# A change to a kernel

A Trainium2 kernel in raw Bass. Each change is traced through the code before it is run; then its result is given, and at the end why.

## The inputs

From the reference program:

~~~python
D_MODEL = 1024
BATCH = 1
SEQ = 1024
DEPTH = 1
D_MIX = D_MODEL
D_POOL = D_MIX // 2
POOL_WINDOWS = (2, 4, 8, 16)
N_POOL_GROUPS = len(POOL_WINDOWS)
POOL_GROUP = D_POOL // N_POOL_GROUPS
HEAD_DIM = 64
D_ATTN = D_MIX - D_POOL
N_HEADS = D_ATTN // HEAD_DIM
N_KV_HEADS = 2
GQA_GROUP = N_HEADS // N_KV_HEADS
D_KV = N_KV_HEADS * HEAD_DIM
WINDOW = 128
BLOCK = 128
IN_WIDTHS = (D_POOL, D_POOL, D_ATTN, D_KV, D_KV, D_ATTN)
D_IN = sum(IN_WIDTHS)
EPS = 1e-6
NEG_INF = -1e30
CHUNK = 64
Q_BLOCK = 128
H_FOX = 8
H_CHK = 8
W_FOX = H_FOX * HEAD_DIM
W_CHK = H_CHK * HEAD_DIM
LEFT_CHUNKS = 8
MAX_REL = 128
N_REL = 2 * MAX_REL + 1
N_BRANCH = 2
D_FF = 4 * D_MODEL
NEG = -1e30
N_IN = 3 * W_FOX + H_FOX + 3 * W_CHK + N_BRANCH * D_MODEL
SPLITS = tuple(np.cumsum([W_FOX, W_FOX, W_FOX, H_FOX, W_CHK, W_CHK, W_CHK]).tolist())
_drawn_inputs = setup_inputs
def setup_inputs(seed=0):
    out = dict(first_inputs(seed))
    for name, value in second_inputs(seed + 1).items():
        if name != "x":
            out[name + "_2"] = value
    return out
def setup_inputs(seed=0):
    import zlib
    import numpy as np
    out = dict(_drawn_inputs(seed))
    spreads = {}
    factors = {'attn_sinks': 5.432,
     'norm1_2': 8.0,
     'rel_bias_2': 3.264,
     'norm2_2': 3.597,
     'final_norm_2': 2.673}
    for name, (base, spread) in spreads.items():
        noise = np.random.default_rng([zlib.crc32(name.encode()), seed]).standard_normal(out[name].shape)
        drawn = base * np.exp(spread * noise) if base else spread * noise
        out[name] = __import__('jax').numpy.asarray(drawn.astype(out[name].dtype))
    for name, factor in factors.items():
        out[name] = (out[name] * factor).astype(out[name].dtype)
    return out
~~~

## The kernel

This version passes the check below. Parts that the changes do not touch are left out, as marked.

~~~python
import concourse.bass as bass
from concourse import mybir
from contextlib import ExitStack
F32 = mybir.dt.float32
F32R = mybir.dt.float32r
ALU = mybir.AluOpType
ACT = mybir.ActivationFunctionType
EPS = 1e-6
NEG = -1e30
BIG = 3.0e38
H = 512
ROUNDS = 6
# ... lines 13 to 17 left out
        self.stream, self.value, self.cost, self.emit, self.after = stream, value, cost, emit, after
# ... lines 19 to 21 left out
class Stream:
    def __init__(self, plan, engine, name, urgency, unit=1, slack=0):
        self.engine, self.name, self.urgency, self.unit = engine, name, urgency, unit
# ... lines 25 to 27 left out
        plan.streams.append(self)
    def __call__(self, cost, emit, *after):
        flat, todo = [], list(after)
        while todo:
            a = todo.pop(0)
            if isinstance(a, (list, tuple)):
                todo = list(a) + todo
            elif a is not None:
                flat.append(a)
        s = Step(self, self.unit * (len(self.steps) + 1), cost, emit, flat)
        self.steps.append(s)
        return s
class Plan:
# ... lines 41 to 55 left out
    def backward(self, queues, end):
        users = {}
        last = {}
        for e, q in queues.items():
            for i, s in enumerate(q):
                users.setdefault(s, [])
                if i + 1 < len(q) and e == "tensor":
                    users[s].append((q[i + 1], 0))
                elif s.value < s.stream.unit * len(s.stream.steps):
                    users[s].append((s.stream.steps[s.value // s.stream.unit], 0))
                for d in s.after:
                    users.setdefault(d, []).append((s, delay(d.stream.engine, e) + s.stream.slack))
# ... lines 68 to 70 left out
    def forward(self, ranked):
# ... lines 72 to 74 left out
        at = {s.name: 0 for s in self.streams}
# ... lines 76 to 80 left out
        while left:
            best = None
            for e, streams in by.items():
                mine = None
                for s in streams:
                    i = at[s.name]
# ... lines 87 to 101 left out
            if best is None:
                stuck = [(s.name, at[s.name], [(d.stream.name, d.value) for d in s.steps[at[s.name]].after
                                               if d.done is None])
                         for s in self.streams if at[s.name] < len(s.steps)]
                raise ValueError("no step can begin: %r" % stuck[:12])
# ... lines 107 to 117 left out
            at[s.name] += 1
            queues[e].append(st)
# ... lines 120 to 129 left out
def delay(source, sink):
    return 260 if sink == "tensor" else 200 if source == "tensor" or source == sink else 140
class Ring:
    def __init__(self, n):
        self.n, self.next, self.users = n, 0, [[] for _ in range(n)]
# ... lines 135 to 137 left out
        old, self.users[i] = self.users[i], []
        return i, old
    def free(self, i, *steps):
        self.users[i] = [s for s in steps if s is not None]
# ... lines 142 to 145 left out
def act(n):
    return 95 + 0.83 * n
# ... lines 148 to 155 left out
def two_block_kernel(nc, xt, w1, wo1, w2, wfa, wba, wbb, wo2, wup, wdn, poolw, vec, alibi, relb,
# ... lines 157 to 166 left out
    with ExitStack() as scope:
# ... lines 168 to 170 left out
        def region(*groups):
# ... lines 172 to 183 left out
            holds.append(size)
# ... lines 185 to 208 left out
        vt = sb(scope, "vt", [128, H])
# ... lines 210 to 219 left out
        region([("PTa", [128, 2, 2, H], F32R), ("rsb", [128, 2, H], F32)],
# ... lines 221 to 223 left out
               [("nb", [128, 2, 1024], F32), ("os", [128, 2, 256], F32), ("fat", [128, 8, 24], F32),
                ("cq", [128, 8, 8], F32), ("LL", [128, 8, 8], F32), ("triu", [128, 128], F32)])
        tg = sb(scope, "tg", [128, 2, H])
        T = named
        xa, C, y, xb, xe = T["xa"], T["C"], T["y"], T["xb"], T["xe"]
        acc, hb = T["acc"], T["hb"]
        def ps(name):
            return scope.enter_context(nc.psum_tensor(name, [128, H], F32))
        S = [ps("S%d" % i) for i in range(2)]
# ... lines 233 to 250 left out
        a_ev = Stream(P, "scalar", "act_evac", 3)
# ... lines 252 to 276 left out
        on_pool = [False]
        def split(src, dst_hi, dst_lo, waits, *loads_after, rows=1):
# ... lines 279 to 281 left out
            hi = a_w(act(1024), lambda e: e.copy(dst_hi, Wr[:, r, :]), ld, waits)
            sub = g_w if on_pool[0] else v_w
            lo = sub(pool2(1024) if on_pool[0] else dve_shared(1024), lambda e: e.tensor_tensor(
# ... lines 285 to 291 left out
        def mm_group(out_ap, terms, waits, cost):
            n = len(terms)
            last = None
            for i in range(0, n, 4):
                part = terms[i:i + 4]
                def emit(e, part=part, i=i):
                    for j, (st, mv, _) in enumerate(part):
                        m = e.matmul(out_ap, st, mv, start=(i + j == 0), stop=(i + j == n - 1))
                    return m
                need = [s for t in part for s in t[2]]
                last = pe(cost * len(part), emit, waits if i == 0 else None, need)
# ... lines 303 to 312 left out
        k_order = list(range(8))
# ... lines 314 to 326 left out
        def run_jobs(order, evac, keep=()):
            for src, key, halves in order:
                job = kept.pop(key) if key in kept else weights(src)
                if key in keep:
                    kept[key] = job
                for half in halves:
                    d, t = proj(job, half)
                    w_ring.free(job[0], t)
                    for x in later:
                        x[0] -= 1
                    while later and later[0][0] <= 0:
                        later.pop(0)[1]()
                    f = evac(key, half, d, t)
                    if f:
                        later.append(list(f))
        def split_to(hi_ap, lo_ap, src, n, waits, after, pool_lo):
            hi = a_norm(act(n), lambda e: e.copy(hi_ap, src), after, waits)
# ... lines 344 to 351 left out
        z = g_n(500, lambda e: e.memset(vt[:, :], 0.0))
        for i in range(n_warm):
            warm = pe_warm(430 if i < 12 else 215, lambda e: e.matmul(S[0][:, 0:128], vt[:, 0:128], vt[:, 0:128], start=True, stop=True), z)
        vt_free = [warm]
# ... lines 356 to 367 left out
        def squares(half, k, src, ready, cs=every, add=None):
            part, x, n = acc[:, half, cs], src[:, half, k, cs], cs.stop - cs.start
            if k == 0:
                s = a_sq(act(n), lambda e: e.activation(part, x, ACT.Square), ready, acc_free[half])
            else:
                i, old = hb_ring.take()
                s = a_sq(act(n), lambda e: e.activation(hb[:, i, cs], x, ACT.Square), ready, old)
                s = (add or v_sq)((pool2 if add else dve_shared)(n), lambda e: e.tensor_tensor(
                    part, part, hb[:, i, cs], ALU.add), s, acc_free[half])
                hb_ring.free(i, s)
            acc_free[half] = [s]
        def rstd(half, cs=every, bank=PV, old=None, extra=None, alone=None):
# ... lines 380 to 382 left out
            def sums(e, src=acc[:, half, cs], at=0):
                for b in range(b0, b1):
                    m = e.matmul(bank[:, at + b:at + b + 1], src[:, (b - b0) * 128:(b - b0 + 1) * 128], ones[:, 0:1],
# ... lines 386 to 405 left out
        def to_h(half, k, src, gcol, rs, waits):
# ... lines 407 to 410 left out
            hi = a_norm(act(H), lambda e: e.copy(Hh[:, half, k, :], hb[:, i, :]), a, waits)
# ... lines 412 to 431 left out
        for half in range(2):
# ... lines 433 to 443 left out
            rsb_ready[half] = a_norm(act(H), lambda e, half=half: e.copy(rsb[:, half, :], PV[:, :]), rs)
# ... lines 445 to 453 left out
        def q_evac(QQ, half, d, t, waits):
            cs, bank = cols(half), DB[d]
            h0 = a_ev(act(H), lambda e: e.activation(QQ(0)[0:64, cs], bank[0:64, :], ACT.Copy, scale=0.125), t, waits)
            h1 = a_ev(act(H), lambda e: e.activation(QQ(1)[64:128, cs], bank[64:128, :], ACT.Copy, scale=0.125), t)
# ... lines 458 to 463 left out
        def k_evac(K, kset, half, d, t, waits):
            cs, bank = cols(half), DB[d]
            r = [slice(0, 64), slice(64, 128)]
            for h in range(2):
                hi = a_ev(act(H), lambda e, h=h: e.copy(K[r[h], h, 0, cs], bank[r[h], :]), t, waits)
            ends = [hi]
            for h in range(2):
                lo = v_ev(dve(H), lambda e, h=h: e.tensor_tensor(
                    K[r[h], h, 1, cs], bank[r[h], :], K[r[h], h, 0, cs].bitcast(F32), ALU.subtract), hi)
                ends.append(lo)
                ends.append(dma(d_k[kset][half][h], K[r[1 - h], h, :, cs].bitcast(F32), K[r[h], h, :, cs].bitcast(F32),
# ... lines 475 to 477 left out
        def v_copy(d, t, scale=None):
            if scale is not None:
                a = v_ev(dve(H), lambda e: e.tensor_tensor(vt[:, :], DB[d][:, :], rsb[:, scale, :], ALU.mult), t,
                         rsb_ready[scale], vt_free[0])
            else:
                a = a_ev(act(H), lambda e: e.copy(vt[:, :], DB[d][:, :]), t, vt_free[0])
            d_ring.free(d, a)
            return a
        def v_evac(V, half, ready, waits):
            d, old = d_ring.take()
            def tr(e):
                for b in range(4):
                    m = e.transpose(DB[d][:, b * 128:b * 128 + 128], vt[:, b * 128:b * 128 + 128], ident)
                return m
            t = pe(4 * 109, tr, ready, old)
            vt_free[0] = t
            src = DB[d][:, :].rearrange("p (b h c) -> p b h c", b=4, h=2)
            dst = V[:, :, half * 4:half * 4 + 4, :].rearrange("p h b c -> p b h c")
            hi = a_ev(act(H), lambda e: e.copy(dst[:, :, :, 0:64], src), t, waits)
# ... lines 497 to 546 left out
        def swa_back(row):
# ... lines 548 to 563 left out
            hi = a_pt(act(n), lambda e: e.copy(ph[:, lo_col:H], TB[ti][:, lo_col:H]), t, xold, norm1_end)
# ... lines 565 to 576 left out
            for hh in range(2):
                ct = C[hh * 64:hh * 64 + 64, half, 4 + qt, (b % 4) * 128:(b % 4) * 128 + 128]
                c = a_o(act(128), lambda e, hh=hh, ct=ct: e.copy(ct, PV[64:128, hh * 128:hh * 128 + 128]), p, norm1_end)
# ... lines 580 to 590 left out
        tg_ring = Ring(2)
        def silu2(d, t):
            i, old = tg_ring.take()
            a = a_ev(act(H), lambda e: e.activation(tg[:, i, :], DB[d][:, :], ACT.Tanh, scale=0.5), t, old)
            s = v_ev(dve(H), lambda e: e.scalar_tensor_tensor(tg[:, i, :], tg[:, i, :], 1.0, DB[d][:, :],
# ... lines 596 to 602 left out
        def ev1(key, half, d, t):
# ... lines 604 to 616 left out
            elif kind == "ag":
                s, st = silu2(d, t)
                ct = C[:, half, 4 + i, :]
                f = v_ev(dve_shared(H), lambda e: e.scalar_tensor_tensor(ct, ct, 0.5, tg[:, s, :], ALU.mult, ALU.mult),
                         st, o_done[i, half])
                tg_ring.free(s, f)
# ... lines 623 to 658 left out
        def pool_mix(g, half, s, st):
# ... lines 660 to 663 left out
                f = v_ev(dve(H), lambda e: e.scalar_tensor_tensor(
                    C[:, half, g, :], DB[m][:, :], sm[:, 8 + g:9 + g], tg[:, s, :], ALU.mult, ALU.mult),
                    mx, st, hsc, norm1_end)
                d_ring.free(m, f)
                tg_ring.free(s, f)
# ... lines 669 to 672 left out
        both = [0, 1]
# ... lines 674 to 676 left out
        def together(half, *jobs):
# ... lines 678 to 688 left out
            for (wh, wl, hi, lo, key), (d, old) in zip(jobs, banks_):
                f = ev1(key, half, d, t)
                if f:
                    later.append(list(f))
# ... lines 693 to 695 left out
        for (n, key), (wh, wl) in zip(first, places):
            resident.append((wh, wl, *split(w1[n], wh, wl, None), key))
# ... lines 698 to 700 left out
        on_pool[0] = True
        d_ring.n = 5
        d_ring.users += [list(s_ring.users[i]) for i in range(2)]
# ... lines 704 to 720 left out
        run_jobs(J([(10, ("q", 2), both)]), ev1)
        attention1(2)
        run_jobs(J([(11, ("q", 3), both)]), ev1)
        attention1(3)
        run_jobs(J([(14 + i, ("ag", i), both) for i in range(3)]), ev1)
# ... lines 726 to 728 left out
        on_pool[0] = False
# ... lines 730 to 732 left out
        run_jobs(J(pool_jobs + [(17, ("ag", 3), both)]), ev1)
# ... lines 734 to 741 left out
        for half in range(2):
            old = h_users[half]
            for i, k in enumerate(k_order):
                h_ready[half][k] = list(split_to(Hh[:, half, k, :], Hl[:, half, k, :], C[:, half, k, :], H,
                                                 old, c_done[half, k], i % 3 == 1))
        y_ready = {}
        def ev2(n, half, d, t):
            cp = a_ev(act(H), lambda e: e.copy(y[:, half, n, :], DB[d][:, :]), t, h_ready[half][n], h_ready[half][7], h_ready[half][k_order[4]])
# ... lines 750 to 752 left out
        def residual_and_norm(half):
            rs = rstd(half)
            xs = []
            for k in range(8):
# ... lines 757 to 760 left out
                xs.append(b)
# ... lines 762 to 770 left out
        for half in range(2):
            on_pool[0] = False
            run_jobs([(wo1[n], n, [half]) for n in range(8)], ev2)
# ... lines 774 to 779 left out
        fT = tg[0:16, :, :].rearrange("p a b -> p (a b)")
        cq, LL, triu = T["cq"], T["LL"], T["triu"]
        tri_ld = once("dma_triu", triu[:, :], consts[:, 320:448], 64, norm2_end)
        f_parts = {}
        def forget_weights():
            r, rold = raw_ring.take()
            w, wold = w_ring.take()
            ld = dma(d_w[r], Wr[:, r, 0:64], wfa, 32, rold)
            src = Wr[:, r, 0:64].rearrange("p (k c) -> p k c", k=8)
            dst = Wh[:, w, 0:128].rearrange("p (k c) -> p k c", k=8)
            hi = a_w(act(64), lambda e: e.copy(dst[:, :, 0:8], src), ld, wold)
            lo = v_w(dve(64), lambda e: e.tensor_tensor(dst[:, :, 8:16], src, dst[:, :, 0:8].bitcast(F32),
                                                        ALU.subtract), hi)
            raw_ring.free(r, hi, lo)
            return w, dst, lo
        def forget_proj(job, half):
            w, Wf, ready = job
            d, old = d_ring.take()
            terms = [(Wf[:, k, :], Hh[:, half, k, :], h_ready[half][k][0:1] + [ready]) for k in range(8)]
            terms += [(Wf[:, k, :], Hl[:, half, k, :], h_ready[half][k]) for k in range(8)]
            t = mm_group(DB[d][0:16, :], terms, old, 227)
            w_ring.free(w, t)
            h_users[half] = t
            c = a_ev(act(H), lambda e: e.copy(fT[:, half * H:half * H + H], DB[d][0:16, :]), t)
            d_ring.free(d, c)
            f_parts[half] = c
        def forget_cumulate():
            _, old = pv_ring.take()
            def tr(e):
                for b in range(8):
                    m = e.transpose(PV[:, b * 16:b * 16 + 16], fT[:, b * 128:b * 128 + 128], cst[0:16, 0:16])
                return m
            t = pe_norm(8 * 109, tr, f_parts[0], f_parts[1], old)
            tg_ring.free(0, t)
            tg_ring.free(1, t)
            ft = fat[:, :, 0:16]
            z, m_, a_ = fat[:, :, 16:24], fat[:, :, 0:8], fat[:, :, 8:16]
            cp = a_sq(act(128), lambda e: e.copy(ft, PV[:, 0:128].rearrange("p (b c) -> p b c", b=8)), t, norm2_end)
            v = v_res(80, lambda e: e.tensor_tensor(z, fat[:, :, 0:8], fat[:, :, 8:16], ALU.add), cp)
            v = v_res(80, lambda e: e.tensor_tensor(z, z, vc[:, FB:FB + 8].unsqueeze(1).broadcast_to([128, 8, 8]),
                                                   ALU.add), v)
            v = v_res(80, lambda e: e.tensor_scalar(m_, z, 0.0, None, ALU.min), v)
            v = v_res(80, lambda e: e.scalar_tensor_tensor(a_, z, 0.0, m_, ALU.max, ALU.subtract), v)
            a = a_sq(300, lambda e: e.activation(a_, a_, ACT.Exp, scale=-1.0), v)
            v = v_res(80, lambda e: e.tensor_scalar(a_, a_, 1.0, None, ALU.add), a)
            a = a_sq(1600, lambda e: e.activation(a_, a_, ACT.Ln), v)
            v = v_res(80, lambda e: e.tensor_tensor(LL[:, :, :], m_.rearrange("p b h -> p h b"),
                                                   a_.rearrange("p b h -> p h b"), ALU.subtract), a)
            L2 = LL[:, :, :].rearrange("p h b -> p (h b)")
            def cum(e):
                e.matmul(PV[:, 0:64], triu[:, :], L2, start=True, stop=True)
                return e.matmul(PV[:, 64:128], ones, L2, start=True, stop=True)
            t = pe_norm(900, cum, v, cp, tri_ld)
            a = a_sq(act(64), lambda e: e.copy(LL[:, :, :], PV[:, 64:128].rearrange("p (h b) -> p h b", h=8)), t)
            for b in range(1, 7):
                v = v_res(80, lambda e, b=b: e.tensor_tensor(LL[:, :, b], LL[:, :, b - 1], LL[:, :, b], ALU.add), a if b == 1 else v)
            c0 = v_res(100, lambda e: e.tensor_copy(cq[:, :, 0:1], PV[:, 0:64].rearrange("p (h b) -> p h b", h=8)[:, :, 0:1]), v)
            c1 = v_res(100, lambda e: e.tensor_tensor(cq[:, :, 1:8], PV[:, 0:64].rearrange("p (h b) -> p h b", h=8)[:, :, 1:8],
                                                     LL[:, :, 0:7], ALU.add), v)
            t = pe_norm(109, lambda e: e.transpose(PV[0:64, 128:256], cq[:, :, :].rearrange("p h b -> p (h b)"), ident), c1)
            a = a_sq(act(128), lambda e: e.activation(triu[0:64, :], PV[0:64, 128:256], ACT.Copy, scale=-1.0), t)
            pv_ring.free(0, a)
            s = dma(d_s[2], cd, triu[0:64, :], 32, a)
            return c1, s
        slot = []
        for par in range(2):
            slot.append({"QQ": T["QQ%d" % par], "K": T["K%d" % par], "V": T["V%d" % par]})
# ... lines 847 to 849 left out
        cstate = {}
        pair_end = {}
        o_spill = {}
        def head_bias(hd):
            s = hd % 2
            if hd < 8:
                ld = dma(d_nb[s], nb[:, s, :],
                         bass.AP(cd.tensor, hd * 1024, [[0, 128], [1, 1024]]), 512, nb_free[s], cstate["spill"])
# ... lines 858 to 865 left out
        def row_front(hd, qb, bias):
            par, hh = (hd // 2) % 2, hd % 2
            sl = slot[par]
# ... lines 869 to 876 left out
            if fox:
                ci = (hd * 8 + qb)
                cap = cq[:, :, :].rearrange("p h b -> p (h b)")[:, ci:ci + 1]
                bb = g_b(pool(nk), lambda e: e.tensor_scalar(buf, nb[:, s, 0:nk], 1.0, cap, ALU.mult, ALU.add),
                         bias, pold, cstate["cq"], x_end)
# ... lines 882 to 917 left out
        def pair_back(hd, j, rows):
            par, hh = (hd // 2) % 2, hd % 2
            sl = slot[par]
            q0, q1 = 2 * j, 2 * j + 1
            blocks = []
            for kb in range(rows[0]["k0"], q1 + 1):
                qs = [q for q, r in ((0, rows[0]), (1, rows[1])) if r["k0"] <= kb <= 2 * j + q]
                blocks.append((kb, qs))
            full = [b for b in blocks if len(b[1]) == 2]
            part = [b for b in blocks if len(b[1]) == 1]
            groups, cur, used = [], [], 0
            for b in full + part:
                if used + len(b[1]) > 4:
                    groups.append(cur)
                    cur, used = [], 0
                cur.append(b)
                used += len(b[1])
            groups.append(cur)
# ... lines 936 to 938 left out
            for gi, grp in enumerate(groups):
# ... lines 940 to 942 left out
                for kb, qs in grp:
                    lay.append((kb, qs, off))
# ... lines 945 to 955 left out
                hi = a_pt(act(off), lambda e, ph=ph, ti=ti, off=off: e.copy(ph, TB[ti][:, 0:off]), t, xold, x_end)
# ... lines 957 to 974 left out
            c = a_o(act(256), lambda e: e.copy(osb[0:64, oi, :], PV[64:128, 0:256]), pp, oold, x_end)
# ... lines 976 to 989 left out
        def ev3(key, half, d, t):
# ... lines 991 to 993 left out
                old = pool_end
            elif pr == 1:
                old = y_end if kind == "k" else y0_end
            else:
                old = pair_end[pr - 2]
            if kind == "q":
                st2["q", pr, half] = q_evac(lambda h: sl["QQ"][:, h, :], half, d, t, old)
            elif kind == "k":
                st2["k", pr, half] = k_evac(sl["K"], pr % 2, half, d, t, old)
            else:
                c = v_copy(d, t)
                def later():
                    st2["v", pr, half] = v_evac(sl["V"], half, c, old)
                return 1, later
# ... lines 1008 to 1021 stand in the diff
        gbv = lambda n, cs: gb_r[:, n, cs] if n < 1 else gb_x[:, n - 1, cs]
        def gate_place(i):
            return ma if i < 8 else gbv
        def gates(ids, waits=None):
            def ev(i, half, d, t):
                if waits is None:
                    s, old = tg_ring.take()
                    dst = tg[:, s, :]
                else:
                    dst, old = gate_place(i)(i % 8, cols(half)), waits
                a = a_ev(act(H), lambda e: e.activation(dst, DB[d][:, :], ACT.Tanh, scale=0.5), t, old)
                d_ring.free(d, a)
                if waits is None:
                    w = dma(d_g[s], gd[i, :, cols(half)], dst, 256, a)
                    tg_ring.free(s, w)
                    gate_end[i, half] = w
                    gate_spill[s] = w
                else:
                    gate_end[i, half] = a
            run_jobs([(w2[24 + i], i, both) for i in ids], ev)
# ... lines 1042 to 1049 stand in the diff
            n_spilled += windows[pr]
            if pr < 6:
                run_jobs(w2jobs(pr + 2, both), ev3)
        pass6, pass7 = pair_end[6], pair_end[7]
        oh, ol = T["oh"], T["ol"]
        o_ready = {}
        def load_o(which, src, waits):
            for i in range(4):
                o_ready[which, i] = split(src[i], oh[:, i, :], ol[:, i, :], waits, list(o_spill[which, i].values()))
        def branch(job, n2, half, which):
            w, hi, lo = job
            cs = cols(half)
            return product(w, hi, lo, 4, n2 * 4, lambda k: oh[:, k, cs], lambda k: ol[:, k, cs],
                           lambda k: list(o_ready[which, k]))
        g_t = Stream(P, "gpsimd", "pool_sums", 1)
# ... lines 1065 to 1067 left out
        gap = T["gap"][:, :, :].rearrange("p a h -> p (a h)")
        def raw_buf(r):
            return Wr[:, r, :] if r < 3 else gap
        def raw_job(src, n):
            r, old = raw4.take()
            return r, dma(d_w4[r], raw_buf(r)[:, 0:n], src, n // 2, old)
        def wslot(buf, i, kn):
            return buf[:, i // 2, (i % 2) * H:(i % 2) * H + kn * 128].rearrange("p (j f) -> p j f", j=kn)
        def operand(src, kn, *ready):
            i, old = wq.take()
            wh, wl = wslot(Wh, i, kn), wslot(Wl, i, kn)
            hi = a_w(act(128 * kn), lambda e: e.copy(wh, src), ready, old)
            lo = v_w(dve_shared(128 * kn), lambda e: e.tensor_tensor(wl, src, wh.bitcast(F32), ALU.subtract), hi, old)
            return i, hi, lo
# ... lines 1082 to 1088 stand in the diff
            (r0, l0), (r1, l1) = jobs
            A11, A12 = cut(r0)
            A21, A22 = cut(r1)
            sx = [x[:, 0:128 * kn].rearrange("p (j f) -> p j f", j=kn) for x in sx_bufs]
            source, used0, used1 = {}, [], []
            cost = pool2(128 * kn)
            if 5 in which:
                s1 = g_s(cost, lambda e: e.tensor_tensor(sx[0], A21, A22, ALU.add), l1, sx_users[0])
                s2 = g_s(cost, lambda e: e.tensor_tensor(sx[1], sx[0], A11, ALU.subtract), s1, l0, sx_users[1])
                source[6], source[5] = (sx[1], s2), (sx[0], s1)
                used1.append(s1)
            if 7 in which:
                s3 = g_s(cost, lambda e: e.tensor_tensor(sx[2], A11, A21, ALU.subtract), l0, l1, sx_users[2])
                source.update({1: (A11, l0), 2: (A12, l0), 4: (A22, l1), 7: (sx[2], s3)})
                used0.append(s3)
                used1.append(s3)
            if 5 in which:
                s4 = g_s(cost, lambda e: e.tensor_tensor(sx[3], A12, sx[1], ALU.subtract), s2, l0, sx_users[3])
                source[3] = (sx[3], s4)
# ... lines 1108 to 1114 stand in the diff
            source, size, mine, raws = {}, {}, {}, []
            for jobs, cut, kn, which, act_slots in classes:
                found, used = weight_sums(jobs, cut, kn, which)
                source.update(found)
                raws += used
# ... lines 1120 to 1126 stand in the diff
                kn, name = size[p], mine[p]
                w, hi, lo = operand(src, kn, ready)
                lows[p] = lo
                sh, sl = slots[name]
                bank = spare if bk == 3 else banks[set_n][bk]
                first = bk not in begun
                begun.add(bk)
                wh, wl = wslot(Wh, w, kn), wslot(Wl, w, kn)
                terms = [(wh[:, k, :], block_of(sh, k), slot_ready[name][k][0:1] + [hi]) for k in range(kn)]
                terms += [(wh[:, k, :], block_of(sl, k), slot_ready[name][k]) for k in range(kn)]
                terms += [(wl[:, k, :], block_of(sh, k), [lo]) for k in range(kn)]
                t = None
                for i in range(0, len(terms), 4):
                    part = terms[i:i + 4]
                    def emit(e, part=part, i=i, n=len(terms), bank=bank, first=first):
                        for j, (st, mv, _) in enumerate(part):
# ... lines 1143 to 1145 left out
                    t = pe(227 * len(part), emit, (t_ring.users[1] if bk == 3 else gate[bk]) if i == 0 else None,
                           [s for x in part for s in x[2]])
                wq.free(w, t)
                slot_last[name] = [t]
                f = evac(p, bank, t)
                if bk == 3:
                    t_ring.users[1] = [f]
                else:
                    gate[bk] = [f]
# ... lines 1155 to 1166 left out
        def to_half_jobs():
            for i in range(4):
                wq.users[i] = list(w_ring.users[i // 2])
# ... lines 1170 to 1188 left out
        for k in range(4):
            ld = dma(d_o4[k], o_raw[:, k, :], oad[k], 512, att_end, list(o_spill[0, k].values()))
            hi = a_t(act(1024), lambda e, k=k: e.copy(oh[:, k, :], o_raw[:, k, :]), ld, pass6)
            lo = v_t(dve_shared(1024), lambda e, k=k: e.tensor_tensor(
                ol[:, k, :], o_raw[:, k, :], oh[:, k, :].bitcast(F32), ALU.subtract), hi, pass6)
            o_split.append([hi, lo])
# ... lines 1195 to 1202 left out
        for k in range(2):
# ... lines 1204 to 1206 left out
            made["T3"] = v_t(dve_shared(H), lambda e, x=x: less(e, x[1, 0], x[1, 1], x[1, 0]), made["T1"], o_split[k + 2])
            made["T2"] = v_t(dve_shared(H), lambda e, x=x: less(e, x[1, 1], x[1, 1], x[0, 0]), made["T1"], made["T3"])
            made["T4"] = v_t(dve_shared(H), lambda e, x=x: less(e, x[0, 1], x[0, 1], x[1, 1]), made["T2"], o_split[k + 2])
            read = {"T1": made["T2"], "T3": made["T3"], "T2": made["T4"], "T4": made["T4"]}
            for name in ("T2", "T3", "T1", "T4"):
                src, (sh, sl) = x[place[name]], slots[name]
                hi = a_t(act(H), lambda e, sh=sh, src=src, k=k: e.copy(sh[:, k, :], src), made[name], att_end)
                lo = v_t(dve_shared(H), lambda e, sh=sh, sl=sl, src=src, k=k: e.tensor_tensor(
                    sl[:, k, :], src, sh[:, k, :].bitcast(F32), ALU.subtract), hi, read[name])
                slot_ready[name][k] = [hi, lo]
        wq, raw4, d_w4 = Ring(4), Ring(3), d_w
        to_half_jobs()
        banks = [[DB[0], DB[1], DB[2]], [S[0], S[1], TB[0]]]
        bank_old = [[list(d_ring.users[i]) for i in range(3)],
# ... lines 1221 to 1229 stand in the diff
            def gate_times(half, n, c, done, shared=True):
                dst = ma(n, cols(half))
                f = v_ev((dve_shared if shared else dve)(H), lambda e: e.scalar_tensor_tensor(
                    dst, dst, 1.0, c, ALU.add, ALU.mult), done, gate_end[n, half])
                ma_done[n, half] = f
                return f
            def evac(p, bank, t):
                b = bank[:, :]
                if p == 1:
                    s["p1"] = a_ev(act(H), lambda e: e.copy(p1, b), t, part_old[0])
                    return s["p1"]
                if p == 2:
                    return gate_times(0, n0, b, t, False)
                if p == 6:
                    s["u2"] = plus(u2, b, t, s["p1"], part_old[1])
                    return s["u2"]
                if p == 7:
                    s["u3"] = plus(u3, b, t, s["p1"], part_old[2])
                    return s["u3"]
                if p == 4:
                    c = plus(p1, b, t, s["u2"], s["u3"])
                    part_old[0] = [gate_times(0, n0 + 1, p1, c)]
                    return c
                i, dst, key = (2, u3, "u3") if p == 5 else (1, u2, "u2")
                c = v_ev(dve(H), lambda e: e.tensor_tensor(dst, b, dst, ALU.add), t, s[key])
                part_old[i] = [gate_times(1, n0 + 1 if p == 5 else n0, dst, c)]
                return c
            return evac
        def half_cut(r):
            halves = raw_buf(r)[:, 0:H].rearrange("p (i j f) -> p i j f", i=2, j=2)
            return halves[:, 0], halves[:, 1]
        group_n[0] = 1
        for n2 in range(4):
# ... lines 1263 to 1271 stand in the diff
            s_ring.users[i] = bank_old[1][i]
        t_ring.users[0] = bank_old[1][2]
        d_ring.next = 0
        to_whole_jobs()
        branch_a_end = t
        att_end = att_end + [t] + [x for u in sx_users for x in u]
        mixed = {}
        def branch_b(n2):
            job = weights(wbb[n2])
            for half in both:
                for n in (2 * n2, 2 * n2 + 1):
                    d, t = branch(job, n % 2, half, 1)
                    w_ring.free(job[0], t)
                    gv, mv = gbv(n, cols(half)), ma(n, cols(half))
# ... lines 1286 to 1298 left out
        gates(range(12, 13), att_end)
        load_o(1, obd, branch_a_end)
        for i in range(8, n_spilled):
            load_gate(i, branch_a_end, o_ready[1, 3][0])
        gates(range(13, 14), att_end)
        branch_b(0)
        gates(range(14, 15), att_end)
        branch_b(1)
        gates(range(15, 16), att_end)
        g_end = list(h_users)
# ... lines 1309 to 1334 left out
        def norm_h(half, gcol, order):
            rs = rstd(half)
            for k in order:
# ... lines 1338 to 1340 left out
                hi = a_norm(act(H), lambda e, xk=xk, k=k: e.copy(Hh[:, half, k, :], xk), a, h_users[half])
# ... lines 1342 to 1347 left out
        for half in range(2):
            run_jobs([(wo2[n], n, [half]) for n in range(8)], ev4s)
# ... lines 1350 to 1356 left out
        r_ring.users[:] = tg_ring.users
        fs_spill = {}
        d_fs = [Stream(P, "sync", "dma_fs%d" % i, 0, 16) for i in range(2)]
        def ev_up(f, half, d, t):
            i, old = r_ring.take()
            r = tg[:, i, :]
            a = a_ev(act(H), lambda e: e.activation(r, DB[d][:, :], ACT.Relu), t, old, branch_end)
# ... lines 1364 to 1367 left out
        run_jobs([(wup[f], f, [0]) for f in range(4)], ev_up, (2, 3))
# ... lines 1369 to 1375 left out
        for k in range(4):
# ... lines 1377 to 1382 left out
            for name, src, done in (("T1", x[0, 0], t1), ("T3", x[1, 0], t3), ("T2", x[1, 1], t2), ("T4", x[0, 1], t4)):
                sh, sl = slots[name]
                hi = a_tn[name](act(H), lambda e, sh=sh, src=src, k=k: e.copy(sh[:, k, :], src), done, branch_end)
# ... lines 1386 to 1389 left out
        run_jobs([(wup[f], f, [1]) for f in (2, 3, 0, 1)], ev_up)
        slot_last["B12"] = [h_users[1]]
        wq = Ring(4)
        for i in range(4):
            wq.users[i] = list(w_ring.users[i // 2])
# ... lines 1395 to 1398 left out
        for i in range(3):
            raw4.users[i] = list(raw_ring.users[i])
        raw4.users[3] = acc_free[0] + acc_free[1]
        d_w4 = d_w + [Stream(P, "sync", "dma_w3", 2, 16)]
        banks = [[DB[0], DB[1], DB[2]], [S[0], S[1], TB[0]]]
        bank_old = [[list(d_ring.users[i]) for i in range(3)],
                    [list(s_ring.users[0]), list(s_ring.users[1]), list(t_ring.users[0])]]
# ... lines 1406 to 1412 left out
        held = {"p1": list(r_ring.users[0]), "u2": list(r_ring.users[1]), "u3": list(vt_free)}
        stage_old = [list(sums_end), list(sums_end)]
        p1b, u2b, u3b = tg[:, 0, :], tg[:, 1, :], vt[:, :]
        def up_evac(g, separate=False):
# ... lines 1417 to 1421 left out
            def evac(p, bank, t):
                b = bank[:, :]
                if p == 1:
                    s["p1"] = a_ev(act(H), lambda e: e.copy(p1b, b), t, held["p1"])
                    return s["p1"]
                if p == 6:
                    s["u2"] = v_ev(dve(H), lambda e: e.tensor_tensor(u2b, b, p1b, ALU.add), t, s["p1"], held["u2"])
                    if separate:
                        s["c12"] = v_ev(dve_shared(H), lambda e: e.tensor_tensor(one(7), one(7), u2b, ALU.add), s["u2"], s["p3"])
                        held["u2"] = [s["c12"]]
                    return s["u2"]
                if p == 2:
                    r = a_ev(act(H), lambda e: e.activation(one(0), b, ACT.Relu), t, old)
                    f[11] = v_ev(dve(H), lambda e: e.scalar_tensor_tensor(one(0), b, 0.0, one(0), ALU.max, ALU.mult), r)
                    return f[11]
                if p == 7:
                    s["u3"] = v_ev(dve(H), lambda e: e.tensor_tensor(u3b, b, p1b, ALU.add), t, s["p1"], held["u3"])
                    return s["u3"]
                if p == 5:
                    c = v_ev(dve(H), lambda e: e.tensor_tensor(one(2), b, u3b, ALU.add), t, s["u3"], old)
                    held["u3"] = [c]
# ... lines 1443 to 1447 left out
                if p == 4:
                    c = v_ev(dve(H), lambda e: e.tensor_tensor(one(1), b, p1b, ALU.add), t, s["p1"], old)
                    held["p1"] = [s["u2"], s["u3"], c]
                    f[21] = square(1, c)
                    return c
                if separate:
                    s["p3"] = a_ev(act(H), lambda e: e.copy(one(7), b), t, old)
                    return s["p3"]
                c = v_ev(dve(H), lambda e: e.tensor_tensor(one(7), b, u2b, ALU.add), t, s["u2"], old)
                held["u2"] = [c]
                f[12] = square(7, c)
                return c
            def finish():
# ... lines 1461 to 1467 left out
                for i, (o0, o1, done) in enumerate(((0, 3, [f[11], f[21], f[22]]), (3, 4, [t4]), (4, 7, [t1, t2, t3]))):
# ... lines 1469 to 1471 left out
                    sent.append(sp_prev[q])
                f_spill[g] = sent
                stage_old[g % 2] = sent + [t3]
            return evac, finish
# ... lines 1476 to 1481 left out
        def fill(src, kn, after):
# ... lines 1483 to 1489 left out
            for k in range(0, kn, 2):
                h2, l2 = sh[:, k:k + 2, :], sl[:, k:k + 2, :]
                hi = a_f(act(1024), lambda e, h2=h2, l2=l2: e.copy(h2, l2.bitcast(F32)), ld, old)
# ... lines 1493 to 1498 left out
        for g in range(14):
            evac, finish = up_evac(g, g == 0)
            if g == 8:
                std[0] = fill(fsd[0], 4, [f_spill[7], [fs_spill[0, f] for f in range(4)]])
            group([([raw_job(wup[4 + 2 * g + i], 1024) for i in range(2)], up_cut, 4, everything, up_slots)], evac,
# ... lines 1504 to 1507 left out
        def down(n2, half):
# ... lines 1509 to 1511 left out
            for n in (2 * n2, 2 * n2 + 1):
# ... lines 1513 to 1515 left out
                std_done.append(t)
# ... lines 1517 to 1539 left out
        unused.append(std[0])
        for c in range(4):
            reload(1, c, std_done[(0, 5, 7, 7)[c]])
        to_half_jobs()
        p1_old = [held["p1"], held["u2"]]
        def down_evac(n0, par, have):
            p1t = tg[:, par, :]
            s = {}
            def add(half, n, b, t):
                xk = xe[:, half, n, :]
                x_add[half, n] = v_ev(dve(H), lambda e: e.tensor_tensor(xk, b, xk, ALU.add), t, x_add[half, n])
                return x_add[half, n]
            def add_p1(half, n):
                xk = xe[:, half, n, :]
                x_add[half, n] = g_t(pool2(H), lambda e: e.tensor_tensor(xk, xk, p1t, ALU.add), s["p1"], x_add[half, n])
                return x_add[half, n]
# ... lines 1556 to 1576 stand in the diff
                return add(1, n0, b, t)
            return evac
        def down_cut(kn):
            def cut(r):
                tiles = raw_buf(r)[:, 0:256 * kn].rearrange("p (j i f) -> p i j f", i=2, f=128)
                return tiles[:, 0], tiles[:, 1]
            return cut
        chunks = ((1, 4, 2), (2, 4, 6), (3, 4, 10), (0, 2, 0))
        lag = {5: 0, 1: 2}
        classes = {5: (6, 5, 3), 1: (1, 2, 7, 4)}
        now = {5: {}, 1: {}}
        def next_chunk(which, at):
            c, kn, p0 = chunks[at]
            sent = [s for g in range(p0, p0 + kn) for s in f_spill[g]]
            for i, p in enumerate(classes[which]):
                late = std_done[min(5 + i, 7)] if at == 0 and which == 1 else None
                name = fill(fd[p - 1, :, p0:p0 + kn, :], kn, [sent, late])
                if p in now[which]:
                    unused.append(now[which][p])
                now[which][p] = name
        for step in range(18):
            at = {}
            for which in (5, 1):
                n, j = divmod(step - lag[which], 4)
                if 0 <= n < 4:
                    at[which] = n
                    if j == 0:
                        next_chunk(which, n)
            if 5 not in at and std[1] is None:
                unused += [now[5][p] for p in classes[5]]
                std[1] = fill(fsd[1], 4, [fs_spill[1, f] for f in range(4)])
            j = step % 4
            parts = []
            for n in sorted(set(at.values()), reverse=True):
                c, kn, _ = chunks[n]
                jobs = [raw_job(wdn[c, 2 * j + i, :, 1024 - 256 * kn:1024], 256 * kn) for i in range(2)]
# ... lines 1613 to 1619 stand in the diff
        hb_ring = Ring(4)
        for i in range(4):
            hb_ring.users[i] = [s for u in sx_users for s in u]
        d_ring = Ring(5)
        for i in range(5):
            d_ring.users[i] = bank_old[i // 3][i % 3]
        d_ring.next = 3 if group_n[0] % 2 == 1 else 0
        for n in range(8):
            squares(0, n, xe, x_add[0, n])
            sums_done[0] = acc_free[0]
        stores = []
        def store(half, k0, k1, cs, *after, by=None):
            if by:
                stores.append(dma(by, out[half, :, k0:k1, cs], xe[:, half, k0:k1, cs], (cs.stop - cs.start) * (k1 - k0) / 2, after))
                return
            s = d_out[len(stores) % len(d_out)]
            stores.append(dma(s, out[half, :, k0:k1, cs], xe[:, half, k0:k1, cs], (cs.stop - cs.start) * (k1 - k0) / 2,
                              after, stores[-len(d_out):][:1] if len(stores) >= len(d_out) else None))
        def last_finals(cuts, one, other):
# ... lines 1639 to 1656 left out
            cp = a_q(act(n), lambda e: e.copy(spread, PV[:, cs]), rs1, sums_done[0], rs0)
# ... lines 1658 to 1683 left out
        spare = unused.pop(0)
        sh, sl = (x.rearrange("p (j k) h -> p j (k h)", j=2) for x in slots[spare])
        places = [(Wh[:, i, :], Wl[:, i, :]) for i in (w_ring.next % 2, 1 - w_ring.next % 2)]
        places += [(sh[:, j, :], sl[:, j, :]) for j in range(2)]
        olds = [w_ring.users[w_ring.next % 2], w_ring.users[1 - w_ring.next % 2], slot_last[spare], slot_last[spare]]
# ... lines 1689 to 1717 left out
        written = stores + [x1_spill0, x1_spill1, cstate["spill"]] + [s.steps[-1] for s in d_o + d_g + d_sp]
# ... lines 1719 to 1791 left out
~~~

## The check

Each version is built for the chip and then run in the instruction-level simulator with its race detector on. The run must end, and the outputs must be finite and agree with the reference within bounds. A version can fail by a data race, a semaphore race, a deadlock, NaN or inf, wrong values, a read of memory that it has not written, or a refusal by the build. The simulator fills memory that was never written with NaN and refuses most reads of bytes that still belong to an earlier tile.

## Change 1, to the kernel above

~~~diff
--- before.py
+++ after.py
@@ -1008,14 +1008,6 @@
         def w2jobs(pr, halves, kinds="qkv"):
             base = 0 if pr < 4 else 12
             return [(w2[base + {"q": 0, "k": 4, "v": 8}[kd] + pr % 4], (kd, pr), halves) for kd in kinds]
-        run_jobs(w2jobs(0, [0]) + w2jobs(1, [0], "qv"), ev3)
-        forget_proj(forget_weights(), 0)
-        run_jobs(w2jobs(1, [0], "k"), ev3)
-        on_pool[0] = False
-        run_jobs(w2jobs(0, [1]), ev3)
-        forget_proj(forget_weights(), 1)
-        cstate["cq"], cstate["spill"] = forget_cumulate()
-        run_jobs(w2jobs(1, [1]), ev3)
         gate_end = {}
         ma_r, ma_x, gb_r, gb_x = (T[n] for n in ("ma_r", "ma_x", "gb_r", "gb_x"))
         ma = lambda n, cs: ma_x[:, n, cs] if n < 1 else ma_r[:, n - 1, cs]
@@ -1042,8 +1034,17 @@
         d_g = [Stream(P, "sync", "dma_g%d" % i, 0, 16) for i in range(2)]
         d_gl = [Stream(P, "sync", "dma_gl%d" % i, 2, 16) for i in range(4)]
         gate_spill = {}
-        windows = [2, 1, 1, 1, 1, 1, 1, 4]
-        n_spilled = 0
+        run_jobs(w2jobs(0, [0]) + w2jobs(1, [0], "qv"), ev3)
+        forget_proj(forget_weights(), 0)
+        run_jobs(w2jobs(1, [0], "k"), ev3)
+        gates(range(1))
+        on_pool[0] = False
+        run_jobs(w2jobs(0, [1]), ev3)
+        forget_proj(forget_weights(), 1)
+        cstate["cq"], cstate["spill"] = forget_cumulate()
+        run_jobs(w2jobs(1, [1]), ev3)
+        windows = [2, 1, 1, 1, 1, 1, 1, 3]
+        n_spilled = 1
         for pr in range(8):
             attention2(pr)
             gates(range(n_spilled, n_spilled + windows[pr]))
@@ -1082,7 +1083,9 @@
         def block_of(slot, k):
             return slot[k] if isinstance(slot, list) else slot[:, k, :]
         all_order = ((1, 0), (6, 1), (2, 0), (7, 1), (5, 2), (4, 1), (3, 2))
-        one_class_order = ((5, 2), (6, 1), (3, 2), (1, 0), (7, 1), (2, 0), (4, 1))
+        down_order = ((1, 0), (2, 1), (6, 0), (5, 2), (7, 0), (3, 2), (4, 0))
+        down_last_order = ((1, 0), (2, 1), (7, 0), (4, 2))
+        down_first_order = ((5, 2), (6, 0), (3, 2))
         early_order = ((1, 0), (3, 3), (6, 1), (2, 0), (7, 1), (5, 2), (4, 1))
         group_n = [0]
         def weight_sums(jobs, cut, kn, which):
@@ -1108,7 +1111,7 @@
                 used0 += [s2, s4]
                 sx_users[0], sx_users[1] = [s2], [s4]
             return source, ((r0, used0, (1, 2)), (r1, used1, (4,)))
-        def group(classes, evac, spare=None):
+        def group(classes, evac, spare=None, orders=None):
             set_n = group_n[0] % 2
             group_n[0] += 1
             gate = bank_old[set_n]
@@ -1120,7 +1123,7 @@
                 for p in which:
                     size[p], mine[p] = kn, act_slots[p]
             lows, begun = {}, set()
-            for p, bk in early_order if spare else all_order if len(source) == 7 else one_class_order:
+            for p, bk in orders or (early_order if spare else all_order):
                 if p not in source:
                     continue
                 src, ready = source[p]
@@ -1221,9 +1224,9 @@
                     [list(s_ring.users[0]), list(s_ring.users[1]), list(t_ring.users[0])]]
         sx_bufs = [nb[:, 1, 256 * i:256 * i + 256] for i in range(4)]
         sx_users = [list(att_end) for _ in range(4)]
-        part_old = [list(tg_ring.users[0]), list(tg_ring.users[1]), list(vt_free)]
+        part_old = [list(tg_ring.users[0]), list(vt_free), list(tg_ring.users[1])]
         def branch_evac(n0):
-            p1, u2, u3 = tg[:, 0, :], tg[:, 1, :], vt[:, :]
+            p1, u2, u3 = tg[:, 0, :], vt[:, :], tg[:, 1, :]
             s = {}
             def plus(dst, b, *after):
                 return v_ev(dve(H), lambda e: e.tensor_tensor(dst, b, p1, ALU.add), after)
@@ -1263,9 +1266,8 @@
             group([([raw_job(wba[n2][:, i * H:i * H + H], H) for i in range(2)], half_cut, 2, (1, 2, 3, 4, 5, 6, 7), up_slots)],
                   branch_evac(2 * n2))
         t = pe.steps[-1]
-        for i in range(2):
-            tg_ring.users[i] = part_old[i]
-        vt_free[0:] = part_old[2]
+        tg_ring.users[:] = part_old[0], part_old[2]
+        vt_free[0:] = part_old[1]
         for i in range(3):
             d_ring.users[i] = bank_old[0][i]
         for i in range(2):
@@ -1556,21 +1558,25 @@
             def evac(p, bank, t):
                 b = bank[:, :]
                 if p == 1:
-                    s["p1"] = a_ev(act(H), lambda e: e.copy(p1t, b), t, p1_old[par])
-                    p1_old[par] = [add_p1(1, n0 + 1), add_p1(0, n0 + 1)]
+                    f = [add(0, n0, b, t)]
                     if 6 not in have:
-                        p1_old[par].append(add_p1(1, n0))
-                    return s["p1"]
+                        s["p1"] = a_ev(act(H), lambda e: e.copy(p1t, b), t, p1_old[par])
+                        p1_old[par] = [add_p1(1, n0)]
+                        f.append(s["p1"])
+                    return f
+                if p == 2:
+                    return add(0, n0, b, t)
                 if p == 6:
                     f = [add(1, n0, b, t)]
-                    if 1 in have:
-                        p1_old[par].append(add_p1(1, n0))
                     if 7 not in have:
                         f += [add(1, n0 + 1, b, t), add(0, n0 + 1, b, t)]
                     return f
-                if p == 2:
-                    return add(0, n0, b, t)
-                if p in (7, 5):
+                if p == 7:
+                    f = [add(1, n0 + 1, b, t)]
+                    if 6 not in have:
+                        f.append(add(0, n0 + 1, b, t))
+                    return f
+                if p == 5:
                     return add(1, n0 + 1, b, t)
                 if p == 4:
                     return add(0, n0 + 1, b, t)
@@ -1613,7 +1619,8 @@
                 ps = [p for which in at if at[which] == n for p in classes[which]]
                 parts.append((jobs, down_cut(kn), kn, ps, {p: now[which][p] for which in at if at[which] == n
                                                            for p in classes[which]}))
-            group(parts, down_evac(2 * j, step % 2, [p for part in parts for p in part[3]]))
+            group(parts, down_evac(2 * j, step % 2, [p for part in parts for p in part[3]]),
+                  orders=down_order if len(at) == 2 else down_first_order if 5 in at else down_last_order)
         to_whole_jobs()
         for half in range(2):
             acc_free[half] = acc_free[half] + raw4.users[3]
~~~

### Trace

1. The hunks in order.
 - Hunk 1 removes the block-two projection calls (`run_jobs(w2jobs(0, [0])...` to `run_jobs(w2jobs(1, [1]), ev3)`) from their old place.
 - Hunk 2 puts them after `gates` is defined, adds `gates(range(1))` between `forget_proj(..., 0)` and `forget_proj(..., 1)`, and sets `windows` to end in 3 and `n_spilled` to 1. It touches `tg`, `tg_ring`, `gd`, the `d_g` semaphores and `DB` banks.
 - Hunk 3 replaces `one_class_order` by three orders for the down product.
 - Hunks 4 and 5 give `group` an `orders` argument.
 - Hunks 6 and 7 swap `vt` and `tg[:, 1, :]` as u2 and u3 in the branch, with `part_old` to match.
 - Hunk 8 rewrites `down_evac` for the products 1, 2, 6 and 7.
 - Hunk 9 passes `orders` in the 18 down steps.

2. Gate counts. The old windows sum to 2+6+4 = 12. The new ones sum to 2+6+3 = 11, plus 1 at the start, so `n_spilled` ends at 12 as before. Gates 12 to 15 still follow at the later calls, and `range(8, n_spilled)` is unchanged. Gate 0 is issued once, because the loop starts at 1. The names `d_g` and `gate_spill` that `gates` uses are defined above the new call. The count closes.

3. What memory does the new `gates(range(1))` write? With `waits` None, `ev` does `s, old = tg_ring.take()` and `dst = tg[:, s, :]`, once for half 0 and once for half 1. `tg_ring = Ring(2)`, so the two takes cover both slots 0 and 1, whichever comes first. Each runs `a_ev(... e.activation(dst, DB[d][:, :], ACT.Tanh, scale=0.5), t, old)` over 128 partitions, then `w = dma(d_g[s], gd[i, :, cols(half)], dst, 256, a)` and `tg_ring.free(s, w)`.

4. Does anything else live in `tg` at that time? `fT = tg[0:16, :, :].rearrange("p a b -> p (a b)")`. The two slots seen as one row give fT columns 0 to 511 in slot 0 and 512 to 1023 in slot 1. `forget_proj` writes `fT[:, half * H:half * H + H]` with `c = a_ev(...)`, and it never takes a slot from `tg_ring`. The ring hears of fT only in `forget_cumulate`, at `tg_ring.free(0, t)` and `tg_ring.free(1, t)`, after the transposes. Between the first `forget_proj` and that point the ring believes both slots are available, subject to their older users.

5. Trip by trip on the `a_ev` stream. First, `forget_proj(..., 0)` writes `tg[0:16, 0, :]`. Then the K projection of pair 1 is evacuated elsewhere. Next, gate 0's Tanh overwrites `tg[:, 0, :]` and `tg[:, 1, :]`, partitions 0 to 15 included. Then come q, k and v of pair 0, half 1. Last, `forget_proj(..., 1)` writes `tg[0:16, 1, :]`. Then `forget_cumulate` transposes `fT[:, b * 128:b * 128 + 128]` for b = 0 to 7, waiting for `f_parts[0]` and `f_parts[1]`. Blocks b = 0 to 3 come from slot 0, which now holds gate values rather than forget logits. No line restores the logits. So the forget sums of the first 512 tokens are built from tanh values, and the cumulated sums of the later tokens carry the error too.

6. The other side, slot 1. The gate store reads all 128 partitions of `tg[:, 1, :]` by a DMA signalled on `d_g[1]`. The copy `c = a_ev(act(H), lambda e: e.copy(fT[:, half * H:half * H + H], DB[d][0:16, :]), t)` writes partitions 0 to 15 of that slot and waits only for `t`, its matmul. Is the store's completion carried to it indirectly? The matmul waits for `old` of `d_ring`, the `Hh`/`Hl` readiness and the forget weights. `d_ring.free(d, a)` in `gates` names the Tanh `a`, not the store `w`. The forget weights come by their own DMA on `d_w[r]`, started from the sync queue as well. Its completion proves nothing about `w`, since the Trainium skill's page on DMA says that completion is not FIFO per issuing engine and that only the full semaphore count shows the transfer is done. The recorded users of `w` are `tg_ring`, `gate_end` and `gate_spill`, and none of them is read by `forget_proj` or the projections in between. So the DMA read and the ScalarE write of the same 16 partitions are unordered. About four projections lie between them in time, yet no wait orders them.

7. The branch swap. `part_old` index 0 is p1 in `tg[:, 0]`, index 1 is u2 in `vt`, index 2 is u3 in `tg[:, 1]`. The start lists are `tg_ring.users[0]`, `vt_free`, `tg_ring.users[1]`, and the hand-back restores `tg_ring` from 0 and 2 and `vt_free` from 1. In `evac`, p = 5 uses index 2 with u3 and p = 3 uses index 1 with u2. All agree.

8. Down arithmetic, both classes (steps 2 to 15). Bank 0 holds P1, P1+P6, P1+P6+P7, then P1+P6+P7+P4. Bank 1 holds P2. Bank 2 holds P5, then P5+P3. The sums added are (0,n0) P1+P2; (1,n0) P1+P6+P5+P3; (1,n0+1) P5+P1+P6+P7; (0,n0+1) P1+P6+P7+P4. They match the sums that `branch_evac` builds. In steps 0 and 1 (`down_first_order`) P6 stands alone in bank 0 and goes to three blocks, as 7 is absent. In steps 16 and 17 bank 0 holds P1, then P1+P7, P4 is alone in bank 2, and `add_p1(1, n0)` supplies the remaining P1. The values close.

9. PSUM in the steps 16 and 17. For p = 1, `add(0, n0, b, t)` on VectorE and `e.copy(p1t, b)` on ScalarE both read bank 0 after `t` alone, with nothing ordering them against each other. The Trainium skill's PSUM page says a ScalarE read with a VectorE read of one bank and quadrant raises `PSUM_COLLISION`. That is a second possible conflict; whether this detector counts read against read is not shown. The next matmul on bank 0 does wait, through `gate[bk] = [f]`, for both.

10. `orders or (...)` elsewhere: the branch passes seven products and takes `all_order`; the up calls pass `everything`. No printed caller still needs `one_class_order`.

11. Weighing. The surest fault is that gate 0 takes both `tg` slots while fT lives there. Its result is an unordered DMA read against a ScalarE write of `tg[0:16, 1, :]`, present on every schedule, and overwritten logits in slot 0. With the race detector on during the run, the race should be reported before outputs are compared; the PSUM read pair comes much later. The forecast is a data race, with wrong values as the next most likely form.

Verdict before the run: it fails with a data race (chance of passing: 3 in 100).

### Result

The version failed with a data race.

~~~text
PsumBankConflict: PSUM bank conflict (core 0): Activation READ(S0) and the earlier DVE READ(S0) both use PSUM bank 0, partitions 0-31, and nothing orders them: the earlier instruction is DVE instruction #2422 and engine Activation is only synchronized with DVE instructions through #2416.
Prior Instruction I-16065 : DVE TensorTensor wait:S[pe_dense]>=1734 out=[dt.float32@xe_set:[[8192, 128], [1, 512]]] in=[dt.float32@S0_set:[[512, 128], [1, 512]], dt.float32@xe_set:[[8192, 128], [1, 512]]] op=AluOpType.add  update:S[dve_evac]++1
Current Instruction I-19270 : ACT TensorCopy wait:S[dve_evac]>=410 out=[dt.float32@tg_set:[[1024, 128], [1, 512]]] in=[dt.float32@S0_set:[[512, 128], [1, 512]]]  update:S[act_evac]++1
~~~

## Trying a fix

Step 9 found it: DVE #2422 is `add(0, n0, b, t)`, the Activation copy into `tg` is `e.copy(p1t, b)`, both on S0, synchronised only through #2416. The copy needs the add as a wait. Gate 0 of steps 4 to 6 must also leave `fT` alone.

~~~diff
--- before.py
+++ after.py
@@ -1038,9 +1038,9 @@
         forget_proj(forget_weights(), 0)
         run_jobs(w2jobs(1, [0], "k"), ev3)
-        gates(range(1))
         on_pool[0] = False
         run_jobs(w2jobs(0, [1]), ev3)
         forget_proj(forget_weights(), 1)
         cstate["cq"], cstate["spill"] = forget_cumulate()
+        gates(range(1))
         run_jobs(w2jobs(1, [1]), ev3)
         windows = [2, 1, 1, 1, 1, 1, 1, 3]
@@ -1561,5 +1561,5 @@
                     f = [add(0, n0, b, t)]
                     if 6 not in have:
-                        s["p1"] = a_ev(act(H), lambda e: e.copy(p1t, b), t, p1_old[par])
+                        s["p1"] = a_ev(act(H), lambda e: e.copy(p1t, b), t, f[0], p1_old[par])
                         p1_old[par] = [add_p1(1, n0)]
                         f.append(s["p1"])
~~~

The copy now waits for the add, and the next matmul on the bank still waits for both. Gate 0 takes its `tg` slots after `forget_cumulate` has freed them with its transposes, so the logits survive and no store meets an `fT` write. Gates still sum to 12, and gate 0 stays ahead of the first attention pass. The remaining risk is a fault behind the first, perhaps in a left-out line or in the new down orders. Chance of passing: 85 in 100.

The patched version passed the check.

The run confirms that the version passes the check with both mends in. The copy's wait on `f[0]` cures the bank conflict. The move of gate 0 was not run alone, so its need is argued from the code only. Nothing ran on a chip. Given up: the overlap of copy and add, and gate 0's place between the forget projections. The add could wait for the copy instead.

## Why change 1 failed

The rule is on the Trainium skill's PSUM page: two engines may not access one bank and quadrant at once, two reads included. It measured such reads as `PSUM_COLLISION` with mostly wrong data, so a chip run in which they overlap would be harmed (not run). Before the change only ScalarE read bank 0 after product 1; VectorE read it after product 2's matmul, which waited for the copy through `gate[bk] = [f]`.

The trace in hindsight. The trace's lead cause was not the reported one; step 9 had the real pair but ranked it "a second possible conflict". The result settles its doubt: read against read counts.

Step 6, "Its completion proves nothing about `w`": this is too strong, and so is "no wait orders them". The store only reads `tg`, and within one ring a later packet's write comes after an earlier packet's read. If the forget weights' load is issued after the store and covers the rings that the store uses, its full count shows that those reads are over, and the copy follows that load through `hi`, `lo` and the matmul. The printed lines do not settle the order on the sync queue.

Step 11, "the race detector on during the run, the race should be reported": the report was the `S0` pair, and no report named the `tg` store. So "present on every schedule" is unsupported; whether the ring order above or a left-out line ordered that store's reads is not shown.

Step 5's overwrite of `fT` by gate 0 follows from the printed lines, but its wrong values were not shown by a run. The patched version lacks it: gate 0 comes after `forget_cumulate`, whose transposes have read `fT` and free both slots.

To carry over. When an evacuation gains a second reader of a PSUM bank on another engine, and the two share a quadrant, check that one read is ordered after the other, directly or through other waits, not merely that both wait for the matmul; include branches taken only in the last loop trips.
